# A change to a kernel

A Trainium2 kernel in raw Bass. Each change is traced through the code before it is run; then its result is given, and at the end why.

## The inputs

From the reference program:

~~~python
D_MODEL = 1024
BATCH = 1
SEQ = 1024
DEPTH = 1
DEC_BATCH = 8
DEC_SEQ = 4
PAST_LEN = 1024
PAGE_SIZE = 128
POOL_WIDTH = D_MODEL // 2
POOL_WINDOWS = (2, 4, 8, 16)
POOL_GROUP = POOL_WIDTH // len(POOL_WINDOWS)
POOL_HIST = max(POOL_WINDOWS) - 1
ATTN_WIDTH = D_MODEL - POOL_WIDTH
HEAD_DIM = 64
N_HEADS = ATTN_WIDTH // HEAD_DIM
IDX_HEADS = 4
IDX_DIM = 64
TOPK_MAX = 256
Q_BLOCK = 128
D_FF = 4 * D_MODEL
NORM_EPS = 1e-6
NEG_INF = -1e30
IN_SPLITS = (POOL_WIDTH, ATTN_WIDTH, ATTN_WIDTH, ATTN_WIDTH,
             IDX_HEADS * IDX_DIM, IDX_DIM, IDX_HEADS)
IN_WIDTH = sum(IN_SPLITS)
kernel_name = 'hymba_pool_dsa_hybrid_step'
_drawn_inputs = setup_inputs
def setup_inputs(seed: int = 0) -> dict:
    key = jax.random.key(seed)
    ks = jax.random.split(key, 20)
    n_pages = PAST_LEN // PAGE_SIZE
    n_used = DEC_BATCH * n_pages
    n_pool = (n_used * 5) // 4
    f32 = jnp.float32
    nrm = lambda k, s, sc=1.0: jax.random.normal(k, s, f32) * sc
    page_table = jax.random.permutation(ks[7], n_pool)[:n_used].reshape(DEC_BATCH, n_pages).astype(jnp.int32)
    return {
        'x_prompt': nrm(ks[0], (BATCH, SEQ, D_MODEL)),
        'x_sample': nrm(ks[1], (DEC_BATCH, DEC_SEQ, D_MODEL)),
        'cache_k': nrm(ks[2], (DEPTH, n_pool, PAGE_SIZE, N_HEADS, HEAD_DIM)),
        'cache_v': nrm(ks[3], (DEPTH, n_pool, PAGE_SIZE, N_HEADS, HEAD_DIM)),
        'cache_kidx': nrm(ks[4], (DEPTH, n_pool, PAGE_SIZE, IDX_DIM)),
        'state_pool': nrm(ks[5], (DEPTH, DEC_BATCH, POOL_HIST, POOL_WIDTH)),
        'page_table': page_table,
        'ln1': 1.0 + nrm(ks[8], (DEPTH, D_MODEL), 0.1),
        'w_in': nrm(ks[9], (DEPTH, D_MODEL, IN_WIDTH), D_MODEL ** -0.5),
        'w_pool': nrm(ks[10], (DEPTH, len(POOL_WINDOWS), POOL_GROUP, POOL_GROUP), POOL_GROUP ** -0.5),
        'pool_scale': 1.0 + nrm(ks[11], (DEPTH, POOL_WIDTH), 0.1),
        'w_out': nrm(ks[12], (DEPTH, D_MODEL, D_MODEL), D_MODEL ** -0.5),
        'ln2': 1.0 + nrm(ks[13], (DEPTH, D_MODEL), 0.1),
        'w_ff1': nrm(ks[14], (DEPTH, D_MODEL, D_FF), D_MODEL ** -0.5),
        'w_ff2': nrm(ks[15], (DEPTH, D_FF, D_MODEL), D_FF ** -0.5),
        'ln_f': 1.0 + nrm(ks[16], (D_MODEL,), 0.1),
    }
def setup_inputs(seed=0):
    import zlib
    import numpy as np
    out = dict(_drawn_inputs(seed))
    spreads = {}
    factors = {}
    for name, (base, spread) in spreads.items():
        noise = np.random.default_rng([zlib.crc32(name.encode()), seed]).standard_normal(out[name].shape)
        drawn = base * np.exp(spread * noise) if base else spread * noise
        out[name] = __import__('jax').numpy.asarray(drawn.astype(out[name].dtype))
    for name, factor in factors.items():
        out[name] = (out[name] * factor).astype(out[name].dtype)
    return out
~~~

## The kernel

This version passes the check below. Parts that the changes do not touch are left out, as marked.

~~~python
import concourse.bass as bass
from concourse import mybir
from contextlib import ExitStack
def hymba_pool_dsa_step(nc, x_prompt, x_sample, cache_k, cache_v, cache_kidx, state_pool, page_table,
                        ln1, w_in, w_pool, pool_scale, w_out, ln2, w_ff1, w_ff2, ln_f,
                        y_prompt, y_sample, k_prompt, v_prompt, kidx_prompt, pool_prompt,
                        k_sample, v_sample, kidx_sample, pool_sample):
    F = mybir.dt.float32
    R = mybir.dt.float32r
    I = mybir.dt.int32
    BF = mybir.dt.bfloat16
    U8 = mybir.dt.uint8
    ALU = mybir.AluOpType
    ACT = mybir.ActivationFunctionType
    P = 128
    NP, D = x_prompt.shape[1], x_prompt.shape[2]
    NB, TS = x_sample.shape[0], x_sample.shape[1]
    NS = NB * TS
    T = NP + NS
# ... lines 20 to 22 left out
    NPG = page_table.shape[1]
    NPOOL = cache_k.shape[1]
# ... lines 25 to 29 left out
    DFF = w_ff1.shape[2]
    EPS = 1e-6
    NEG = -1e30
    TOPK = min(256, NP // 4)
    NT = NP // P + 1
# ... lines 35 to 37 left out
    TT = [(0, 3), (3, 6), (6, 9)]
    rows = [P] * (NT - 1) + [NS]
    SK = NPG * PAGE + NS
    G = 2
# ... lines 42 to 58 left out
    FG = 4
    NG = DFF // (FG * P)
# ... lines 61 to 81 left out
    with ctx:
# ... lines 83 to 88 left out
        A_V = A_K + C4 * T * 4
# ... lines 90 to 115 left out
        XB = QB * P * 4
        xblk = [at(f"xblk{i}", A_K + i * T * 4 if i < C4 else A_V + (i - C4) * XB, [P, QB, P], F) for i in range(C4 + 1)]
        xslot = [m if m < C4 else m - C4 + 1 if m < KC - 1 else C4 for m in range(KC)]
        sqacc = at("sqacc", A_V + 2 * XB, [P, T], F)
# ... lines 120 to 200 left out
        pages = sm("pages", [1, NB * NPG], I)
        ssq = sm("ssq", [P, NT])
        nrm = sm("nrm", [P, 5, NT])
# ... lines 204 to 207 left out
        ones = at("ones", small[0], [P, P], F)
        rep_r = at("rep_r", small[0], [NS, G, P], R)
        rep = sm("rep", [NS, G, P])
# ... lines 211 to 237 left out
        bank = [ctx.enter_context(nc.psum_tensor(f"bank{b}", [P, 512], F)) for b in range(8)]
        plan, uses = {}, [0] * 8
        def take(name, b):
            plan[name] = (b, uses[b])
            uses[b] += 1
        for i in range(3):
            for k in range(KC):
                take(("xT", 1, i, k), 4 + k % 4)
        take("hist", 6)
        def plan_proj(n):
            for g in range(3):
                take(("proj", n, g), 3 * (n % 2) + g)
        def plan_rows(n):
            for i in range(3):
                take(("rows", n, i), 6 + i % 2)
        head_tiles = [(0, 0), (1, 0), (0, 1), (0, 2), (1, 1), (1, 2)]
        for q, (n, g) in enumerate(head_tiles):
            take(("proj", n, g), q % 4)
        plan_proj(2)
        plan_rows(N_KI)
        for b in range(NB):
            take(("kidxT", b), 3 + b % 2)
        for i in range(3):
            take(("ssc", i), i)
        scored = []
        for pair in range(0, len(ranked), 2):
            for h in range(IH):
                for j in ranked[pair:pair + 2]:
                    for hf, c in enumerate(range(0, P * (j + 1), 512)):
                        take(("score", j, h, hf), 5 + len(scored) % 3)
# ... lines 268 to 270 left out
        for i in range(3):
            take(("ssum", i), 3 + i % 2)
        take("utail", 7)
# ... lines 274 to 277 left out
        for c in range(C4):
            for g in range(3):
                take(("pool", c, g), 3 * (c % 2) + g)
# ... lines 281 to 286 left out
        for u, (j, c) in enumerate(units):
            for hf in range(n_half(j)):
                for e in range(2):
                    take(("qk", 2 * u + e, hf), 2 * (chunks % 2) + e)
                chunks += 1
        turns = 0
        for i, (j, h) in enumerate(heads):
            for hf in range(n_half(j)):
                take(("pT", i, hf), 4 + turns % 2)
                turns += 1
        for q in range(NU // 2):
            take(("o", q), 6 + q % 2)
        def on_act(i, hf):
            return hf == 0 or i % 2 == 0
        KM = C4
        k_tiles = [(m, g) if g < 3 else None for m in range(KM) for g in range(4)]
        v_tiles = [(m, g) for m in range(KM, KC) for g in range(3)]
        v_upto = [min(G * NPG, (8 * t + 12) // 5) for t in range(len(v_tiles))]
        for g in range(G):
            for p in range(NPG):
                for j in range(BG):
                    take(("kT", g, p, j), 3 + (BG * p + j) % 3)
            for i in range(3):
                take(("sqk", g, i), i)
        for t in range(3 * KM):
            take(("proj", N_OUT + t // 3, t % 3), 6 + t % 2)
        for g in range(G):
            for i in range(3):
                take(("spT", g, i), 3 + i)
            take(("so", g), 7 - g)
            take(("soT", g), 7 - g)
        for m in range(KM, KC):
# ... lines 319 to 325 stand in the diff
        take(("R", 0), 7)
        take(("R", 1), 7)
        take(("hs", 2), 6)
        take(("R", 2), 7)
# ... lines 330 to 334 left out
        LB = 2 + FPS * (NG - 1)
# ... lines 336 to 341 left out
        for g in range(2):
            take(("ssqy", g), 7)
            for t in range(*TT[g]):
                for i in range(2):
                    take(("yT", t, i), 4 + (2 * t + i) % 3)
        for name, b in (((6, 0), 4), ((7, 0), 5), ((8, 0), 6), ((6, 1), 0), ((7, 1), 1), ((8, 1), 2)):
            take(("yT",) + name, b)
        take(("ssqy", 2), 7)
# ... lines 350 to 429 left out
        def begin(pe, name):
            b, u = plan[name]
            if u:
                pe.wait_ge(free[b], u)
            return bank[b]
# ... lines 435 to 456 left out
        def _(sp):
            def x_rows(t):
                src = xp[t] if t < NT - 1 else xs_d
                sp.dma_start(xrow[0:rows[t], t, :], src).then_inc(s_x[t], 16)
# ... lines 461 to 467 left out
            sp.dma_start(g2[:, :], ln2[0].rearrange("(k p) -> p k", p=P), allow_slow_non_contiguous=True).then_inc(s_const, 16)
            sp.dma_start(pscale[:, :], pool_scale[0].rearrange("(k p) -> p k", p=P),
                         allow_slow_non_contiguous=True).then_inc(s_const, 16)
# ... lines 471 to 477 stand in the diff
                    w_load(sp, 2)
                for p in range(NPG):
                    pages_in(kidx_rows[:, b, p, :], cki, b, p, s_kl[b])
# ... lines 481 to 490 left out
            def unit_load(i):
                src, g, p = (ck, cv)[i // (G * NPG)], i // NPG % G, i % NPG
# ... lines 493 to 496 left out
                if PS <= i < PS + G * NPG:
                    wait_full(sp, ("kT", (i - PS) // NPG, (i - PS) % NPG, BG - 1))
                elif i >= PS:
                    sp.wait_ge(s_pv, i - PS + 1 - G * NPG)
# ... lines 501 to 516 left out
            for i in range(2 * G * NPG):
# ... lines 518 to 531 left out
            sp.wait_ge(s_pv, G * NPG)
            sp.dma_start(w_att[:, :, :], wout[:, C4:KC, :]).then_inc(s_watt, 16)
            sp.dma_start(lnfc[:, :], ln_f.rearrange("(k p) -> p k", p=P), allow_slow_non_contiguous=True).then_inc(s_lf, 16)
            def down_load(s, i, n0, back):
                n = n0 + i
                sp.wait_ge(s_wlo, n - 1 + 8 * back)
                dst = w_raw[n % 2][:, :].rearrange("p (k n) -> p k n", k=FG)
# ... lines 539 to 545 stand in the diff
                    down_load(r, i, N_FF + 2 * FG, r)
            for i in range(FG):
                down_load(NG - 1, i, N_FF + FG + 8 * (NG - 1), 0)
            for t in range(NT):
# ... lines 550 to 554 left out
        def _(pool):
# ... lines 556 to 586 left out
            for g in range(G):
# ... lines 588 to 591 left out
            pool.wait_ge(s_rep, G * H)
# ... lines 593 to 661 left out
            def pool_part(c, i):
# ... lines 663 to 682 left out
                else:
                    did(nc.gpsimd.tensor_tensor(cur[:, 16:32], cur[:, 16:32], rcnt[:, c, :], ALU.mult))
# ... lines 685 to 696 left out
            def spread(q):
                j, half = q // 2, q % 2
                pool.wait_ge(s_rd, q + 1)
                if q >= 2:
                    wait_full(pool, ("o", q - 2))
                nc.gpsimd.tensor_copy(rdenb[:, q % 2, :, :],
                                      rden[:, j % 2, 4 * half:4 * half + 4].unsqueeze(2).broadcast_to([P, 4, DH])).then_inc(s_rb, 1)
# ... lines 704 to 709 left out
            def mask_sum(j):
                v, r, n = rows_of(j)
                pool.wait_ge(s_mrk, j - ranked[0])
                nc.gpsimd.tensor_tensor(cum[0:r, 0:n], cum[0:r, 0:n], flag[0:r, 0:n], ALU.add).then_inc(s_msum, 1)
                pool.wait_ge(s_msum, j - ranked[0])
                dst = v if j < QB else smask_r[0:r, 0:n]
# ... lines 716 to 724 stand in the diff
            pool.wait_ge(s_nm, H * QB // 2)
            nc.gpsimd.memset(zq[:, :, :, :, :], 0.0).then_inc(s_zq, 1)
            pool.wait_ge(s_zq, 1)
# ... lines 728 to 737 left out
            nc.gpsimd.memset(ones[:, :], 1.0).then_inc(s_one, 1)
# ... lines 739 to 761 left out
            def step_split(n0, r, prev_down, base_):
# ... lines 763 to 765 left out
                    else:
                        last = up_last(i - 2, r, base_)
                    ff_split(block_no(n0 + i, r), last)
                for i in range(FG):
# ... lines 770 to 776 stand in the diff
            for i in range(FG):
                n = n0 + i
                pool.wait_ge(s_w[n % 2], 16 * (n // 2 + 1))
                nc.gpsimd.tensor_tensor(wl_hi[i][:, :], w_raw[n % 2][:, :], zero_w, ALU.add).then_inc(s_whi, 1)
# ... lines 781 to 786 left out
        def _(act):
            act.dma_start(pages[0:1, :], page_table.rearrange("b p -> (b p)").rearrange("(a n) -> a n", a=1)).then_inc(s_page, 16)
# ... lines 789 to 791 left out
            def squares(i):
                a, b_ = TT[i]
                for t in range(a, b_):
# ... lines 795 to 797 left out
                    nc.scalar.activation(sqjunk[t % 2][0:rows[t], :], xrow[0:rows[t], t, :], ACT.Square,
                                         accum_out=ssq[0:rows[t], t:t + 1]).then_inc(s_sq, 1)
                act.wait_ge(s_ms, i + 1)
                nc.scalar.activation(nrm[:, 1, a:b_], nrm[:, 0, a:b_], ACT.Sqrt).then_inc(s_rt, 1)
# ... lines 802 to 809 left out
            def root(name, g):
                c = slice(*TT[g])
                wait_evac(act, name)
                nc.scalar.activation(nrm[:, 1, c], nrm[:, 0, c], ACT.Sqrt).then_inc(s_rt, 1)
# ... lines 814 to 820 left out
            def rows_out(n, dst, i):
                a, b_ = TB[i]
                b = plan[("rows", n, i)][0]
                if i < 2:
                    evac(("rows", n, i), dst[:, a:b_, :], bank[b][:, :].rearrange("p (t n) -> p t n", n=P))
                else:
                    evac(("rows", n, i), dst[0:NS, NT - 1, :], bank[b][0:NS, 0:P])
# ... lines 828 to 858 left out
            for i, (a, b_) in enumerate(TB):
                name = ("rows", N_KI, i)
# ... lines 861 to 864 left out
            for i in range(3):
                wait_evac(act, ("rows", N_KI, i))
# ... lines 867 to 925 left out
            def k_rows_store(c):
                for i in range(3):
                    wait_evac(act, ("rows", N_K + c, i))
# ... lines 929 to 932 left out
            for c in range(C4):
# ... lines 934 to 937 left out
                else:
                    if c >= 2:
                        wait_full(act, ("rows", N_V + c - 2, 2))
                    proj_count(N_V + c, vchunk[:, c % 2, :], vrow[:, :, P * (c - 1):P * c])
            act.wait_ge(s_pooled, C4)
            for c in range(C4):
                if c == 0:
                    proj_count(N_K, kT[:, 0, :], vrow[:, :, P * (C4 - 1):P * C4])
                    for i in range(3):
                        wait_evac(act, ("rows", N_V + C4 - 1, i))
# ... lines 948 to 1015 left out
            def h_out(m, g):
                n, (t0, w) = N_OUT + m, TG[g]
                evac(("proj", n, g), acc[:, m, t0:t0 + w], bank[plan[("proj", n, g)][0]][:, 0:w])
# ... lines 1019 to 1023 left out
            page_out(0)
            h_out(*k_tiles[0])
            for i in range(G * NPG):
                if i + 1 < G * NPG:
# ... lines 1028 to 1035 stand in the diff
                    name = ("spT", g, i)
                    if i < 2:
                        evac(name, sprobT[:, g, 4 * i:4 * i + 4, :], bank[plan[name][0]][:, :].rearrange("p (t n) -> p t n", n=P))
                    else:
# ... lines 1040 to 1051 left out
            def h_square(x):
# ... lines 1053 to 1055 left out
                if m == 0:
                    dst = sqacc[:, t0:t0 + w]
# ... lines 1058 to 1063 left out
            def h_block(m, g):
                h_out(m, g)
# ... lines 1066 to 1075 left out
            for t, (m, g) in enumerate(v_tiles):
# ... lines 1077 to 1083 left out
                if m == KC - 1 and g == 1:
                    root(("hs", 0), 0)
                    soT_out(1)
            root(("hs", 1), 1)
# ... lines 1088 to 1092 left out
            root(("hs", 2), 2)
# ... lines 1094 to 1103 left out
                        t0, w = TG[g]
                        act.wait_ge(s_fs, q0 + q + 3 * FG * r)
                        nc.scalar.activation(hid_hi[slot][:, i, t0:t0 + w], relu[:, (q - 1) % 3, 0:w],
                                             ACT.Copy).then_inc(s_fh, 1)
# ... lines 1108 to 1114 stand in the diff
                ff_high(0, 6 * FG, 2 + FPS, 2 * r2)
            act.wait_ge(*down_done(2 + FPS * (NG - 2), 0))
            ff_high((NG - 1) % 2, 3 * FG * (NG - 1), 2 + FPS * (NG - 2), 0)
            act.wait_ge(s_lf, 16)
            def y_out(t):
# ... lines 1120 to 1123 left out
                nc.scalar.activation(dst, ps[0:rows[t], :], ACT.Identity, scale=nrm[0:rows[t], 4, t:t + 1]).then_inc(freeof(name), 1)
# ... lines 1125 to 1139 left out
            for t in range(*TT[2]):
# ... lines 1141 to 1147 left out
        def _(dve):
# ... lines 1149 to 1153 left out
            def newton(c):
                dve.wait_ge(s_rt, nms[0])
                step_rs(nc.vector.reciprocal(nrm[:, 2, c], nrm[:, 1, c]))
                step_rs(nc.vector.tensor_tensor(nrm[:, 3, c], nrm[:, 2, c], nrm[:, 2, c], ALU.mult))
                step_rs(nc.vector.tensor_tensor(nrm[:, 3, c], nrm[:, 3, c], nrm[:, 0, c], ALU.mult))
                step_rs(nc.vector.tensor_scalar(nrm[:, 3, c], nrm[:, 3, c], -0.5, 1.5, ALU.mult, ALU.add))
                step_rs(nc.vector.tensor_tensor(nrm[:, 4, c], nrm[:, 3, c], nrm[:, 2, c], ALU.mult))
            def stats(i):
                c = slice(*TT[i])
                dve.wait_ge(s_sq, TT[i][1])
                nc.vector.tensor_scalar(nrm[:, 0, c], ssq[:, c], 1.0 / D, EPS, ALU.mult, ALU.add).then_inc(s_ms, 1)
# ... lines 1165 to 1167 left out
            def scale(i):
                for t in range(*TT[i]):
                    v = xrow[0:rows[t], t, :]
                    nc.vector.tensor_scalar(v, v, nrm[0:rows[t], 4, t:t + 1], None, ALU.mult).then_inc(s_xsc, 1)
            def low(i):
                t0, w = TG[i]
                for k in range(KC):
                    name = ("xT", 1, i, k)
                    dve.wait_ge(s_hi, i * KC + k + 1)
                    nc.vector.scalar_tensor_tensor(xn_lo[:, k, t0:t0 + w], bank[plan[name][0]][:, 0:w], g1[:, k:k + 1],
                                                   xn_hi[:, k, t0:t0 + w].bitcast(F), ALU.mult,
                                                   ALU.subtract).then_inc(freeof(name), 1)
            def mean(name, g):
                ps = wait_full(dve, name)
                n = 2 if name == ("hs", 2) else 3
                if n == 2:
                    nc.vector.tensor_scalar(nrm[0:NS, 0, NT - 1:NT], ps[0:NS, 2:3], 1.0 / D, EPS, ALU.mult,
                                            ALU.add).then_inc(s_hmean, 1)
                    dve.wait_ge(s_hmean, 1)
                nc.vector.tensor_scalar(nrm[:, 0, TT[g][0]:TT[g][0] + n], ps[:, 0:n], 1.0 / D, EPS, ALU.mult,
                                        ALU.add).then_inc(freeof(name), 1)
                nms[0] += 1
            stats(0)
            scale(0)
            stats(1)
            low(0)
            scale(1)
# ... lines 1195 to 1199 left out
            for c in range(C4):
                nc.vector.tensor_scalar(rcnt[:, c, :], count16[:, :], float(2 << c), 1.0 / (2 << c),
                                        ALU.min, ALU.mult).then_inc(s_rc, 1)
# ... lines 1203 to 1206 left out
            for c in range(C4):
                nc.vector.tensor_scalar(pscale[:, c:c + 1], pscale[:, c:c + 1], 1.0 / (2 << c), None, ALU.mult).then_inc(s_psc, 1)
# ... lines 1209 to 1217 left out
            for i in range(3):
                wait_evac(dve, ("rows", N_KI, i))
# ... lines 1220 to 1224 left out
            def sample_relu():
                dve.wait_ge(s_ws, IH * 16)
                for i in range(3):
# ... lines 1228 to 1233 left out
                    nc.vector.tensor_scalar(dst, src, 0.0, ws[:, 0:1], ALU.max, ALU.mult).then_inc(free[i], 1)
            relus = [0]
            def scores_sum(entries):
                for j, h, hf, c, w in entries:
                    name = ("score", j, h, hf)
                    dst = score[:, moff[j] + c:moff[j] + c + w]
                    if h == 0:
                        ps = wait_full(dve, name)
                        nc.vector.tensor_scalar(dst, ps[:, 0:w], 0.0, wq[:, j, 0:1], ALU.max, ALU.mult).then_inc(freeof(name), 1)
                    else:
# ... lines 1244 to 1246 left out
                        nc.vector.scalar_tensor_tensor(dst, bank[plan[name][0]][:, 0:w], wq[:, j, h:h + 1], dst,
                                                       ALU.mult, ALU.add).then_inc(freeof(name), 1)
# ... lines 1249 to 1270 left out
            step(nc.vector.tensor_tensor(lim[:, :], sgn[:, :], c_a[:, :], ALU.mult))
            after(0)
            step(nc.vector.tensor_tensor(lim[:, :], lim[:, :], c_b[:, :], ALU.add))
            step(nc.vector.tensor_scalar(sgn[:, :], sgn[:, :], 2.0, -1.0, ALU.mult, ALU.add))
            after(0)
            for i in range(NR - 1, -1, -1):
                v, r, n = rows_of(search[i])
                step(nc.vector.tensor_scalar(v, v, sgn[0:r, i:i + 1], None, ALU.mult))
                if i == ND:
                    after(0)
                    nc.vector.tensor_scalar(lack[:, :], sgn[:, :], 0.0, None, ALU.mult).then_inc(s_cand, 1)
# ... lines 1282 to 1284 left out
            def search_round(it):
# ... lines 1286 to 1300 left out
                nc.vector.tensor_scalar(delta[:, :], lack[:, :], 0.5 if it < ROUNDS - 1 else 0.0, bit, ALU.add,
                                        ALU.mult).then_inc(s_bs, 1)
# ... lines 1303 to 1311 left out
            step(nc.vector.scalar_tensor_tensor(thr[:, a_cols], th[:, a_cols], 1.5 * 2.0 ** -24, th[:, a_cols], ALU.mult, ALU.add))
            for i in range(ND, NR):
                v, r, n = rows_of(search[i])
                step(nc.vector.tensor_scalar(lim[:, i:i + 1], lim[:, i:i + 1], float(n - 1), 0.5, ALU.add, ALU.mult))
# ... lines 1316 to 1324 left out
            step(nc.vector.tensor_tensor(thr[:, a_cols], thr[:, a_cols], lack[:, a_cols], ALU.mult))
# ... lines 1326 to 1329 left out
            step(nc.vector.tensor_tensor(thr[:, :], thr[:, :], sgn[:, :], ALU.mult))
            for i, j in enumerate(search):
                v, r, n = rows_of(j)
                step(nc.vector.tensor_scalar(v, v, sgn[0:r, i:i + 1], None, ALU.mult))
            dve.wait_ge(s_pooled, C4)
            dve.wait_ge(s_pst, (NB + 2) * 16)
            def mask(j, part):
# ... lines 1337 to 1348 left out
                if part == 2 and j > ranked[0]:
                    nc.vector.scalar_tensor_tensor(cum[0:r, 0:n], cum[0:r, 0:n], need[0:r, i:i + 1], eq[0:r, 0:n],
                                                   ALU.is_le, ALU.mult).then_inc(s_mrk, 1)
# ... lines 1352 to 1356 left out
                if part == 4:
                    nc.vector.tensor_scalar(v, cum[0:r, 0:n], -NEG, NEG, ALU.mult, ALU.add).then_inc(s_mask, 1)
# ... lines 1359 to 1374 left out
            def logits(u):
# ... lines 1376 to 1378 left out
                for hf in range(n_half(j)):
                    w = min(512, P * (j + 1) - 512 * hf)
                    m = moff[j] + 512 * hf
                    for i in (2 * u, 2 * u + 1):
# ... lines 1383 to 1386 left out
                        if hf == n_half(j) - 1:
                            for k in range(n_half(j)):
                                wait_evac(dve, ("qk", i, k))
                            if n_half(j) == 2:
                                nc.vector.tensor_scalar(nmx[:, i % 4:i % 4 + 1], mx[:, i % 4, 0:1], mx[:, i % 4, 1:2],
                                                        -DH ** -0.5, ALU.max, ALU.mult).then_inc(s_nm, 1)
                            else:
                                nc.vector.tensor_scalar(nmx[:, i % 4:i % 4 + 1], mx[:, i % 4, 0:1], -DH ** -0.5, None,
                                                        ALU.mult).then_inc(s_nm, 1)
# ... lines 1396 to 1410 left out
            def o_norm(q):
# ... lines 1412 to 1415 left out
                nc.vector.tensor_tensor(onorm[:, q % 2, :, :], v[:, :, 0, :], onorm[:, q % 2, :, :], ALU.mult).then_inc(freeof(name), 1)
# ... lines 1417 to 1431 left out
            def s_logits(g):
# ... lines 1433 to 1440 left out
                nc.vector.tensor_scalar(nmx[:, g:g + 1], mx[:, 2 + g, 0:1], -DH ** -0.5, None, ALU.mult).then_inc(s_nm, 1)
# ... lines 1442 to 1448 left out
            for i in range(G * NPG):
# ... lines 1450 to 1453 left out
            for g in range(G):
# ... lines 1455 to 1461 left out
            def s_norm(g):
# ... lines 1463 to 1465 left out
                nc.vector.tensor_scalar(sorow[:, :], ps[:, :], rden[:, g, 0:1], None, ALU.mult).then_inc(freeof(("so", g)), 1)
            def h_add(x):
# ... lines 1468 to 1473 left out
                v = sqacc[:, t0:t0 + w]
# ... lines 1475 to 1479 left out
            def h_low(g):
                t0, w = TG[g]
                for k in range(KC):
                    dve.wait_ge(s_nh, KC * g + k + 1)
                    nc.vector.scalar_tensor_tensor(hn_lo[:, k, t0:t0 + w], acc[:, k, t0:t0 + w], g2[:, k:k + 1],
                                                   hn_hi[:, k, t0:t0 + w].bitcast(F), ALU.mult, ALU.subtract).then_inc(s_nl, 1)
            def root_columns(g):
                if g:
                    wait_full(dve, ("R", g - 1))
                nc.vector.tensor_copy(rootb[:, :, :], nrm[:, 4, slice(*TT[g])].unsqueeze(2).broadcast_to([P, 3, P])).then_inc(s_hb, 1)
            for t, (m, g) in enumerate(v_tiles):
# ... lines 1491 to 1493 left out
                if v_upto[t] == G * NPG and v_upto[t - 1] < G * NPG:
# ... lines 1495 to 1497 left out
                if m == KC - 1 and g == 1:
                    mean(("hs", 0), 0)
                    newton(slice(*TT[0]))
                    root_columns(0)
            mean(("hs", 1), 1)
            newton(slice(*TT[1]))
# ... lines 1504 to 1511 left out
            nc.vector.tensor_reduce(sqacc[:, NP:T], sqs[:, :, :].rearrange("p k t -> p t k"), mybir.AxisListType.X,
# ... lines 1513 to 1515 left out
            mean(("hs", 2), 2)
            newton(slice(*TT[2]))
# ... lines 1518 to 1520 left out
            def ff_low(slot, q0, base_, r, tiles=[(i, g) for i in range(FG) for g in range(3)]):
                for q in range(len(tiles) + 1):
                    if q < len(tiles):
# ... lines 1524 to 1528 left out
                        nc.vector.scalar_tensor_tensor(relu[:, q % 3, 0:w], bank[b][:, 0:w], 0.0, rstd_b[g][:, :],
                                                       ALU.max, ALU.mult).then_inc(free[b], 1)
# ... lines 1531 to 1536 left out
            def ff_sum(base_, r):
                for m in range(KC):
                    for g, (t0, w) in enumerate(TG):
                        b = 3 * (m % 2) + g
                        dve.wait_ge(full[b], ff_base[b] + base_ + m // 2 + 1 + FPS * r)
# ... lines 1542 to 1548 stand in the diff
                ff_sum(4 + FPS, 2 * r2)
            ff_low((NG - 1) % 2, 3 * FG * (NG - 1), 2 + FPS * (NG - 2), 0)
            ff_sum(4 + FPS * (NG - 2), 0)
            def y_add(q):
# ... lines 1553 to 1559 left out
            def y_out(t):
                name = ("yT", t, 1)
                ps = wait_full(dve, name)
                dst = yrow[:, t, 512:D] if t < NT - 1 else ysrow[:, 512:D]
                nc.vector.tensor_scalar(dst, ps[0:rows[t], :], nrm[0:rows[t], 4, t:t + 1], None, ALU.mult).then_inc(freeof(name), 1)
            for q, (g, i, m) in enumerate(last_tiles):
# ... lines 1566 to 1573 left out
                if g and e == 2:
                    mean(("ssqy", g - 1), g - 1)
                    newton(slice(*TT[g - 1]))
            y_add(len(last_tiles) - 1)
            mean(("ssqy", 2), 2)
            newton(slice(*TT[2]))
            for t in range(*TT[2]):
                y_out(t)
        @block.tensor
        def _(pe):
            pe.wait_ge(s_ident, 6 + IH)
            def mm(out, lhsT, rhs, start, stop):
                return nc.tensor.matmul(out, lhsT, rhs, start=start, stop=stop)
            def norm_T(i):
                a, b_ = TT[i]
                pe.wait_ge(s_xsc, b_)
                for k in range(KC):
                    ps = begin(pe, ("xT", 1, i, k))
                    for t in range(a, b_):
                        last = nc.tensor.transpose(ps[:, P * (t - a):P * (t - a) + rows[t]],
                                                   xrow[0:rows[t], t, P * k:P * k + P], ident[0:rows[t], 0:rows[t]])
                    last.then_inc(fullof(("xT", 1, i, k)), 1)
            def three(ps, a_hi, a_lo, b_hi, b_lo, first, end):
                mm(ps, a_hi, b_hi, first, False)
                mm(ps, a_hi, b_lo, False, False)
                return mm(ps, a_lo, b_hi, False, end)
            def proj_tile(n, g, by_k=False):
# ... lines 1601 to 1603 left out
                ps = begin(pe, ("proj", n, g))
# ... lines 1605 to 1616 left out
            def to_rows(n, src, i):
# ... lines 1618 to 1621 left out
                ps = begin(pe, ("rows", n, i))
                for t in range(a, b_):
                    last = nc.tensor.transpose(ps[0:rows[t], P * (t - a):P * (t - a) + P],
                                               src[:, P * t:P * t + rows[t]], ident[:, :])
                last.then_inc(fullof(("rows", n, i)), 1)
# ... lines 1627 to 1634 left out
            ps = begin(pe, "hist")
# ... lines 1636 to 1642 left out
            def kidx_T(b):
                ps = begin(pe, ("kidxT", b))
# ... lines 1645 to 1649 left out
            def sample_pages(b):
                if b == 0:
                    for i in range(2):
                        begin(pe, ("ssc", i))
                for h in range(IH):
                    for i in range(2):
                        r = slice(DI * i, DI * i + DI)
                        last = mm(bank[i][NS * h:NS * h + NS, :], zqi[r, i, h, NS * b:NS * b + NS], kidxT[r, b % 2, :],
# ... lines 1658 to 1660 left out
            def sample_own(b):
                if b == 0:
                    begin(pe, ("ssc", 2))
                for h in range(IH):
                    last = mm(bank[2][NS * h:NS * h + NS, 0:NS], zqi[0:DI, 0, h, NS * b:NS * b + NS], qiT[0:DI, 2, NP:T],
# ... lines 1666 to 1668 left out
            def prompt_scores(entries):
                for j, h, hf, c, w in entries:
                    name = ("score", j, h, hf)
                    ps = begin(pe, name)
                    t0 = P * j - RT
                    mm(ps[:, 0:w], qst[:, 0, h, t0:t0 + P], kst[:, c:c + w], True, False)
                    mm(ps[:, 0:w], qst[:, 1, h, t0:t0 + P], kst[:, c:c + w], False, True).then_inc(fullof(name), 1)
# ... lines 1676 to 1699 left out
            for i in range(3):
                w = 512 if i < 2 else NS
                ps = begin(pe, ("ssum", i))
                mm(ps[0:NS, 0:w], hsum[:, :], srel[:, 512 * i:512 * i + w], True, True).then_inc(fullof(("ssum", i)), 1)
# ... lines 1704 to 1718 left out
            for c in range(C4):
                pe.wait_ge(s_pooled, c + 1)
                for g, (t0, w) in enumerate(TG):
                    name = ("pool", c, g)
                    ps = begin(pe, name)
                    mm(ps[:, 0:w], wpool[:, c, :], pooled[:, c, t0:t0 + w], True, True).then_inc(fullof(name), 1)
# ... lines 1725 to 1734 left out
            def p_T(i):
                j, h = heads[i]
                pe.wait_ge(s_exp, i + 1)
                for hf in range(n_half(j)):
                    ps = begin(pe, ("pT", i, hf))
# ... lines 1740 to 1743 left out
            def pv(u):
                j, c = units[u]
                name = ("o", u // 2)
                ps = begin(pe, name) if c % 2 == 0 else bank[plan[name][0]]
# ... lines 1748 to 1751 left out
                for k in range(j + 1):
                    for e in range(2):
                        h = 2 * c + e
                        last = mm(ps[DH * e:DH * e + DH, c0:c0 + P], vrow[:, k, DH * h:DH * h + DH],
# ... lines 1756 to 1768 left out
            for i in range(3):
                wait_evac(pe, ("rows", N_V + C4 - 1, i))
# ... lines 1771 to 1786 left out
            pe.wait_ge(s_rep, G * H + 1)
            pe.wait_ge(s_mask, NR)
            def page_T(i):
                g, p = i // NPG, i % NPG
                pe.wait_ge(s_pg[i % PS], 16 * BG * (i // PS + 1))
                for j in range(BG):
                    ps = begin(pe, ("kT", g, p, j))
# ... lines 1794 to 1796 left out
            def sqk(i):
                g, p = i // NPG, i % NPG
                b = p // 4
                if p % 4 == 0:
                    begin(pe, ("sqk", g, b))
                c0 = PAGE * (p % 4)
                mm(bank[b][:, c0:c0 + PAGE], rep_r[:, g, :], smask_r[0:NS, PAGE * p:PAGE * p + PAGE], True, False)
                for c in range(C4):
                    for j in range(BG):
                        if c == 0:
                            wait_evac(pe, ("kT", g, p, j))
                        last = mm(bank[b][HQ * j:HQ * j + HQ, c0:c0 + PAGE],
# ... lines 1809 to 1812 left out
                if p == NPG - 1:
                    begin(pe, ("sqk", g, 2))
                    mm(bank[2][:, 0:NS], rep_r[:, g, :], smask_r[0:NS, NPG * PAGE:SK], True, False)
                    for c in range(C4):
                        for j in range(BG):
                            last = mm(bank[2][HQ * j:HQ * j + HQ, 0:NS],
# ... lines 1819 to 1821 left out
            def sp_T(g):
                pe.wait_ge(s_exp, len(heads) + g + 1)
                for i in range(3):
                    ps = begin(pe, ("spT", g, i))
# ... lines 1826 to 1830 left out
            def s_pv_(i):
# ... lines 1832 to 1836 left out
                ps = begin(pe, name) if p == 0 else bank[plan[name][0]]
                v = G * NPG + i
                pe.wait_ge(s_pg[v % PS], 16 * BG * (v // PS + 1))
                for j in range(BG):
                    last = mm(ps[HQ * j:HQ * j + HQ, :], sprobT[:, g, p, HQ * j:HQ * j + HQ], page[v % PS][:, j, :],
                              p == 0, False)
                last.then_inc(s_pv, 1)
                if p == NPG - 1:
                    for j in range(BG):
                        last = mm(ps[HQ * j:HQ * j + HQ, :], sprobT[0:NS, g, NPG, HQ * j:HQ * j + HQ],
                                  vrow[0:NS, NT - 1, :], False, True)
                    last.then_inc(fullof(name), 1)
            def so_T(g):
                wait_evac(pe, ("so", g))
                ps = begin(pe, ("soT", g))
# ... lines 1852 to 1854 left out
            def out_tile(m, g, part):
# ... lines 1856 to 1860 left out
                if part == 0:
                    begin(pe, ("proj", n, g))
                    pe.wait_ge(s_xb[xi], 32 if C4 <= m < KC - 1 else 16)
                    a, b_ = TT[g]
# ... lines 1865 to 1869 left out
                if part == 1 and g == 2:
                    mm(ps[:, NP - t0:w], wh[:, 0, :], cc_hi[:, 0, NP:T], False, False)
                for k in range(C4, KC) if part == 0 else range(C4):
                    h = NP - t0 if part == 1 and g == 2 and k == 0 else w
                    mm(ps[:, 0:h], wh[:, k, :], cc_hi[:, k, t0:t0 + h], False, False)
                    mm(ps[:, 0:w], wh[:, k, :], cc_lo[:, k, t0:t0 + w], False, False)
                    last = mm(ps[:, 0:w], wl[:, k, :], cc_hi[:, k, t0:t0 + w], False, k == C4 - 1)
                if part == 1:
                    last.then_inc(fullof(("proj", n, g)), 1)
            def h_sums(g):
                ps = begin(pe, ("hs", g))
                pe.wait_ge(s_one, 1)
                pe.wait_ge(s_sqa, sq_adds.index((KC - 1, g)) + (1 if g < 2 else 2))
                for t in range(*TT[g]):
                    last = mm(ps[0:rows[t], t - 3 * g:t - 3 * g + 1], sqacc[:, P * t:P * t + rows[t]], ones[:, 0:1], True, True)
                last.then_inc(fullof(("hs", g)), 1)
            def root_T(g):
                ps = begin(pe, ("R", g))
                pe.wait_ge(s_hb, g + 1)
                for t in range(*TT[g]):
                    c0 = P * (t - 3 * g)
                    last = nc.tensor.transpose(ps[:, c0:c0 + rows[t]], rootb[0:rows[t], t - 3 * g, :],
                                               ident[0:rows[t], 0:rows[t]])
# ... lines 1893 to 1899 stand in the diff
            page_T(0)
            k_tile(0)
            for i in range(G * NPG):
# ... lines 1903 to 1910 stand in the diff
                out_tile(m, g, 1)
                if t == 0:
                    sp_T(1)
                if t == 6:
# ... lines 1915 to 1924 left out
            def sample_out():
                wait_evac(pe, ("soT", G - 1))
                pe.wait_ge(s_watt, 16)
                for i in range(2):
                    ps = begin(pe, ("smp", i))
                    for c in range(C4):
                        last = mm(ps[NS * c:NS * c + NS, :], sampT[:, c, :], w_att[:, c, 512 * i:512 * i + 512], True, True)
                    last.then_inc(fullof(("smp", i)), 1)
            def sample_out_T():
# ... lines 1934 to 1936 left out
                ps = begin(pe, "smpT")
# ... lines 1938 to 1940 left out
                for k in range(KC):
                    last = mm(ps[:, NS * k:NS * k + NS], smp_sb[:, P * k:P * k + P], hsum[:, :], False, k == KC - 1)
# ... lines 1943 to 1973 left out
            for i, g in first_tiles:
                pe.wait_ge(s_wlo, N_FF + i + 1)
                if i == 0:
                    pe.wait_ge(s_nl, KC * (g + 1))
                up_tile(N_FF + i, i, g, 0, 0)
                if (i, g) == (0, 0):
                    sample_out()
# ... lines 1981 to 1993 stand in the diff
                down(1, N_FF + 2 * FG + 8, 4 + FPS, 2, 2 * r2)
            n0 = N_FF + FG + 8 * (NG - 2)
            up(n0, 2 + FPS * (NG - 2), 0)
            down((NG - 2) % 2, n0 + FG, 4 + FPS * (NG - 2), NG - 1, 0)
            def y_sums(g):
                ps = begin(pe, ("ssqy", g))
                pe.wait_ge(s_ypad, 1)
                pe.wait_ge(s_ysa, (KC - 1) * (g + 1))
                for t in range(*TT[g]):
                    last = mm(ps[:, t - 3 * g:t - 3 * g + 1], ysq[:, P * t:P * t + P], ones[:, 0:1], True, True)
                last.then_inc(fullof(("ssqy", g)), 1)
            def y_T(t, i):
                ps = begin(pe, ("yT", t, i))
                pe.wait_ge(s_yg, KC * (t // 3) + 4 * i + 4)
                for k in range(4):
                    last = nc.tensor.transpose(ps[0:rows[t], P * k:P * k + P], ygT[:, 4 * i + k, P * t:P * t + rows[t]],
                                               ident[:, :])
                last.then_inc(fullof(("yT", t, i)), 1)
            n0 = N_FF + FG + 8 * (NG - 1)
            slot = (NG - 1) % 2
            pe.wait_ge(s_fl, 3 * FG * NG)
# ... lines 2015 to 2029 left out
            for t in range(*TT[2]):
# ... lines 2031 to 2060 left out
~~~

## The check

Each version is built for the chip and then run in the instruction-level simulator with its race detector on. The run must end, and the outputs must be finite and agree with the reference within bounds. A version can fail by a data race, a semaphore race, a deadlock, NaN or inf, wrong values, a read of memory that it has not written, or a refusal by the build. The simulator fills memory that was never written with NaN and refuses most reads of bytes that still belong to an earlier tile.

## Change 1, to the kernel above

~~~diff
--- before.py
+++ after.py
@@ -319,7 +319,7 @@
             for g in range(3):
                 take(("proj", N_OUT + m, g), 3 * (m % 2) + g)
         take(("hs", 0), 7)
-        take(("hs", 1), 7)
+        take(("hs", 1), 6)
         take(("smp", 0), 6)
         take(("smp", 1), 7)
         take("smpT", 6)
@@ -471,7 +471,7 @@
             sp.dma_start(wpool[:, :, :], w_pool[0].rearrange("g c d -> c g d")).then_inc(s_const, 16)
             sp.wait_ge(s_page, 16)
             def pages_in(dst, src, b, p, sem_):
-                r = sp.value_load(pages[0:1, b * NPG + p:b * NPG + p + 1], min_val=0, max_val=NPOOL - 1)
+                r = sp.value_load(pages[0:1, b * NPG + p:b * NPG + p + 1])
                 sp.dma_start(dst, src[bass.ds(r, 1)].rearrange("o t d -> (o t) d")).then_inc(sem_, 16)
             for b in range(NB):
                 if b == 2:
@@ -539,7 +539,7 @@
                 sp.dma_start(dst, wf2[s, i]).then_inc(s_w[n % 2], 16)
             for i in range(2, FG):
                 up_load(0, i, N_FF, 0)
-            with sp.Fori(0, NG - 1) as r:
+            for r in range(NG - 1):
                 for i in range(FG):
                     up_load(r + 1, i, N_FF + FG, r)
                 for i in range(FG):
@@ -716,9 +716,9 @@
                 nc.gpsimd.tensor_scalar(dst, cum[0:r, 0:n], -NEG, NEG, ALU.mult, ALU.add).then_inc(s_mask, 1)
             def rows_half(q0, q1):
                 for q in range(q0, q1):
+                    spread(q)
                     if q % 2 == 1 and q // 2 + ranked[0] + 1 <= QB:
                         mask_sum(q // 2 + ranked[0] + 1)
-                    spread(q)
                     if q >= 1:
                         o_low(q - 1)
             rows_half(0, QB + 2)
@@ -770,7 +770,7 @@
                     last = up_last(i + 2, r, base_) if i < 2 else down_last(i - 2, r, base_ + 2)
                     ff_split(block_no(n0 + FG + i, r), last)
             step_split(N_FF + FG, 0, [up_last(2, 0, 0), up_last(3, 0, 0)], 2)
-            with pool.Fori(0, NG - 2) as r:
+            for r in range(NG - 2):
                 step_split(N_FF + FG + 8, r, [down_last(2, r, 4), down_last(3, r, 4)], 2 + FPS)
             n0 = N_FF + FG + 8 * (NG - 1)
             pool.wait_ge(full[5], ff_base[5] + LB - 2)
@@ -1028,8 +1028,8 @@
                     page_out(i + 1)
                 if i == NPG:
                     s_exp_(0)
-                if i and k_tiles[i]:
-                    h_out(*k_tiles[i])
+                if i + 1 < G * NPG and k_tiles[i + 1]:
+                    h_out(*k_tiles[i + 1])
             s_exp_(1)
             def spT_out(g):
                 for i in (0, 2):
@@ -1108,7 +1108,7 @@
             def down_done(base_, r):
                 return full[5], ff_base[5] + base_ + FPS * r
             ff_high(0, 0, 0, 0, first_tiles)
-            with act.Fori(0, (NG - 2) // 2) as r2:
+            for r2 in range((NG - 2) // 2):
                 act.wait_ge(full[5], ff_base[5] + 2 + 2 * FPS * r2)
                 ff_high(1, 3 * FG, 2, 2 * r2)
                 act.wait_ge(*down_done(2 + FPS, 2 * r2))
@@ -1542,7 +1542,7 @@
                         v = acc[:, m, t0:t0 + w]
                         nc.vector.tensor_tensor(v, bank[b][:, 0:w], v, ALU.add).then_inc(free[b], 1)
             ff_low(0, 0, 0, 0, first_tiles)
-            with dve.Fori(0, (NG - 2) // 2) as r2:
+            for r2 in range((NG - 2) // 2):
                 ff_low(1, 3 * FG, 2, 2 * r2)
                 ff_sum(4, 2 * r2)
                 ff_low(0, 6 * FG, 2 + FPS, 2 * r2)
@@ -1893,7 +1893,7 @@
                 last.then_inc(fullof(("R", g)), 1)
             pe.wait_ge(s_zq, 1 + 2 * C4)
             def k_tile(i):
-                if k_tiles[i]:
+                if i < G * NPG and k_tiles[i]:
                     pe.wait_ge(s_olo, 2 * min(TT[k_tiles[i][1]][1], QB))
                     out_tile(*k_tiles[i], 0)
                     out_tile(*k_tiles[i], 1)
@@ -1903,8 +1903,7 @@
                 if i + 1 < G * NPG:
                     page_T(i + 1)
                 sqk(i)
-                if i:
-                    k_tile(i)
+                k_tile(i + 1)
             sp_T(0)
             for t, (m, g) in enumerate(v_tiles[:-2]):
                 out_tile(m, g, 0)
@@ -1981,13 +1980,12 @@
                 if (i, g) == (0, 1):
                     sample_out_T()
                     root_T(0)
-                if (i, g) == (1, 0):
+                if (i, g) == (1, 1):
                     root_T(1)
-                if (i, g) == (1, 1):
                     h_sums(2)
                 if (i, g) == (0, 2):
                     root_T(2)
-            with pe.Fori(0, (NG - 2) // 2) as r2:
+            for r2 in range((NG - 2) // 2):
                 up(N_FF + FG, 2, 2 * r2)
                 down(0, N_FF + 2 * FG, 4, 1, 2 * r2)
                 up(N_FF + FG + 8, 2 + FPS, 2 * r2)
~~~

### Trace

1. Hunks in order.
 - Plan: `("hs", 1)` moves from PSUM bank 7 to bank 6, so use numbers on `full`/`free` 6 and 7 change.
 - SP `pages_in`: `value_load` loses `min_val=0, max_val=NPOOL - 1`.
 - SP, Pool, Act, DVE and PE: five `Fori` loops of the feed-forward become `range`; `w_raw`, `s_w`, `s_wlo` and banks 0 to 5 are touched.
 - Pool `rows_half`: `spread(q)` now precedes `mask_sum`; `s_rd`, `s_rb`, `s_mrk`, `s_msum`, `s_mask`, `cum`.
 - Act page loop: `h_out` uses `k_tiles[i + 1]` instead of `k_tiles[i]`.
 - PE: `k_tile` gains `i < G * NPG`, and `k_tile(i + 1)` follows `sqk(i)`.
 - PE first tiles: `root_T(1)` moves from after (1,0) to after (1,1), just before `h_sums(2)`.

2. Bank 6 after the plan edit. In take order its uses up to hs(2) end with: a proj of the k tiles, so(1), soT(1), hs(1), smp(0), smpT, hs(2). Bank 7, up to R(2): so(0), soT(0), hs(0), smp(1), R(0), R(1), R(2). `take` numbers uses, `begin` waits `free[b] >= u`, and `freeof`, `fullof` and `wait_evac` go by name, so the numbers follow the plan. The printed PE order is `sample_out` after (0,0) (smp 0, smp 1), then `sample_out_T` and `root_T(0)` after (0,1), then `root_T(1)`, `h_sums(2)`, `root_T(2)`. Both banks see their takes in order from smp onward.

3. Does hs(1) in bank 6 collide with soT(1)? `begin` makes PE wait until soT(1) is evacuated. Act does `root(("hs", 0), 0)` and then `soT_out(1)` before `root(("hs", 1), 1)`, so Act does not wait on hs(1) before freeing soT(1). `soT_out(1)` needs `so_T(1)` issued on PE ahead of `h_sums(1)`. Those two calls lie in lines 1915 to 1924, which are left out. DVE frees hs(1) in `mean(("hs", 1), 1)`, and smp(0) waits for that free. The Trainium skill's PSUM page reports a collision when two engines touch one bank and quadrant together; `pe.wait_ge(free[b], u)` keeps PE out until the reader has completed.

4. Could `free[6]` be met by a different increment? soT(1) is freed by Act and hs(1) by DVE, but DVE's read waits on full of hs(1), which follows PE's wait for the soT(1) free. The increments are chained.

5. `value_load` without bounds. The register still comes from `pages[0:1, b * NPG + p:...]`, which Act loads and SP waits for with `s_page` at 16. The values are a permutation of n_pool = 80, in 0 to 79, inside `cache_kidx`'s 80 pages. The address at run time is unchanged. Whether a default range upsets `bass.ds(r, 1)` is builder behaviour that no printed line settles.

6. Unrolled loops. NG = 4096 / 512 = 8. SP ran r = 0 to 6 and `range(NG - 1)` gives 0 to 6; Pool 0 to 5; Act, DVE and PE 0 to 2. The printed sync arguments are linear in r: `n - 1 + 8 * back` with back = 0, 3 and 6 is n-1, n+23 and n+47; `ff_base[5] + 2 + 2 * FPS * r2` likewise. Integers already enter these helpers: `down_load(NG - 1, i, ..., 0)`, `step_split(N_FF + FG, 0, ...)`, `ff_sum(..., 0)`. Buffers go by `n % 2` of a static n, and an eight-block trip keeps the parity. All five engines change together, so counts agree: same instructions, same increments.

7. PE first tiles. The placements require (0,1) before (1,0), since R(0) precedes R(1) on bank 7. Does putting R(1) after (1,1) starve anything? `up_tile` (1,1) waits weight block 1 on `s_wlo`. Up tiles fill 12 places and down tiles 24, over banks 0 to 5, so the first four need no relu of the same group to free a bank if the hidden bank choice is round-robin. DVE's `root_columns(1)` waits R(0), already issued. `root_columns(2)` waits R(1), which is issued before hs(2), and DVE's `mean(("hs", 2), 2)` is not needed by R(1). `h_sums(2)` waits `s_sqa`, fed by the smpT path after (0,1). Deferral by one tile closes no cycle on the printed lines.

8. k tiles. KM = 4, so `k_tiles` has 16 entries, with None at 3, 7, 11 and 15. PE now emits `k_tile(0)`, then after `sqk(0)` tile 1, after `sqk(2)` nothing, after `sqk(3)` tile 4, after `sqk(13)` tile 14, after `sqk(14)` nothing, and after `sqk(15)` `k_tile(16)`, where `i < G * NPG` is false and indexing is skipped. Act emits `h_out` 0, 1, 2, 4, ..., 14 with its own guard. Both visit 12 tiles in the same order, t = 0 to 11 alternating banks 6 and 7.

9. Is there a cycle between Act and PE? In trip i PE does `page_T(i+1)`, `sqk(i)`, tile i+1; Act does `page_out(i+1)`, then `h_out(i+1)`. `sqk(i)` needs kT of page i, and Act evacuates its part of that page in its trip i-1 (page 0 before the loop). First trip: `page_T(1)`, Act evacuates its part of page 1, PE `sqk(0)`, tile 1, Act `h_out` tile 1. Trip 8: Act enters `s_exp_(0)` before `h_out(9)`, needing group 0 logits; `sqk(7)` was issued in trip 7. Last: `s_exp_(1)` follows `sqk(15)`. Closed for these two engines. Tile 4 now precedes `page_T(5)`. If SP queued that tile's weight behind a page load waiting on page 5, it would stall; lines 518 to 531 are left out. The operand waits themselves (`s_xb[xi]`, `s_olo`) are kept.

10. Pool order. q = 1 formerly did `mask_sum(3)` then `spread(1)` if ranked[0] = 2; now `spread(1)` first waits `s_rd` for 2. Does that need mask 3? Block 0's logits use block 0's mask, and mask 3 feeds block 3. The middle trip q = 5 does `spread(5)` for block 2 before `mask_sum(5)`; q = 11 does block 5 before `mask_sum(8)`. The data lead is three blocks. The remaining route is DVE's in-order queue: if DVE waited on `s_msum` or `s_mask` for the `mask_sum` of trip q before issuing reciprocal q, a cycle would form. DVE's mask waits and the `s_rd` increments are in left-out lines. `mask_sum` keeps its own `s_mrk` and `s_msum` waits, so the move makes no race: `spread` writes `rdenb` and `mask_sum` touches `cum`, distinct buffers.

11. Weighing. No printed line gives a certain fault. The riskiest points are `spread` ahead of `mask_sum` (a possible deadlock through DVE's queue), then the earlier k tile against SP's load order, then the unbounded `value_load`. The riskiest new access is hs(1) in bank 6, closed by `pe.wait_ge(free[b], u)`. The forecast is a pass, with deadlock the main alternative.

Verdict before the run: it passes the check (chance of passing: 69 in 100).

### Result

The version passed the check. It also gave the right result on a Trainium2 chip.

## Why change 1 passed

A near version failed with a data race:

~~~text
PsumBankConflict: PSUM bank conflict (core 0): DVE READ(bank7) and the earlier PE WRITE(bank7) both use PSUM bank 7, partitions 0-31, and nothing orders them: the earlier instruction is PE instruction #3770 and engine DVE is only synchronized with PE instructions through #3736.
Prior Instruction I-12219 :  PE Matmult out=[dt.float32@bank7_set+6:[[512, 128], [1, 1]]] in=[dt.float32@ones_152_set:[[128, 128], [1, 1]], dt.float32@sqacc_73_set+640:[[1056, 128], [1, 128]]] start_tensor_calc=True stop_tensor_calc=True tile_size=(128, 128) tile_position=(0, 0)  update:S[bank7_full]++1
[cut]
~~~

From that version to this one:

~~~diff
--- before.py
+++ after.py
@@ -320,5 +320,5 @@
                 take(("proj", N_OUT + m, g), 3 * (m % 2) + g)
         take(("hs", 0), 7)
-        take(("hs", 1), 7)
+        take(("hs", 1), 6)
         take(("smp", 0), 6)
         take(("smp", 1), 7)
@@ -1181,10 +1181,9 @@
                 ps = wait_full(dve, name)
                 n = 2 if name == ("hs", 2) else 3
-                o = 4 if name == ("hs", 1) else 0
                 if n == 2:
                     nc.vector.tensor_scalar(nrm[0:NS, 0, NT - 1:NT], ps[0:NS, 2:3], 1.0 / D, EPS, ALU.mult,
                                             ALU.add).then_inc(s_hmean, 1)
                     dve.wait_ge(s_hmean, 1)
-                nc.vector.tensor_scalar(nrm[:, 0, TT[g][0]:TT[g][0] + n], ps[:, o:o + n], 1.0 / D, EPS, ALU.mult,
+                nc.vector.tensor_scalar(nrm[:, 0, TT[g][0]:TT[g][0] + n], ps[:, 0:n], 1.0 / D, EPS, ALU.mult,
                                         ALU.add).then_inc(freeof(name), 1)
                 nms[0] += 1
@@ -1879,10 +1878,9 @@
                     last.then_inc(fullof(("proj", n, g)), 1)
             def h_sums(g):
-                ps = bank[7] if g == 1 else begin(pe, ("hs", g))
-                o = 4 if g == 1 else 0
+                ps = begin(pe, ("hs", g))
                 pe.wait_ge(s_one, 1)
                 pe.wait_ge(s_sqa, sq_adds.index((KC - 1, g)) + (1 if g < 2 else 2))
                 for t in range(*TT[g]):
-                    last = mm(ps[0:rows[t], o + t - 3 * g:o + t - 3 * g + 1], sqacc[:, P * t:P * t + rows[t]], ones[:, 0:1], True, True)
+                    last = mm(ps[0:rows[t], t - 3 * g:t - 3 * g + 1], sqacc[:, P * t:P * t + rows[t]], ones[:, 0:1], True, True)
                 last.then_inc(fullof(("hs", g)), 1)
             def root_T(g):
~~~

The place most easily broken is `h_sums(1)`, whose matmuls write while DVE may still read the `hs(0)` sums. Here `take(("hs", 1), 6)` puts them in bank 6, and `ps = begin(pe, ("hs", g))` waits on `free[6]` until `soT(1)`, the previous user, has been evacuated. DVE's `mean(("hs", 0), 0)` reads bank 7, so the two may overlap. `smp(0)`, next in bank 6, waits in turn for the free that `mean(("hs", 1), 1)` gives.

The near version kept `hs(1)` in bank 7 and took `ps = bank[7]` for g == 1, with no `free` wait, relying on column offset 4. The message's PE write is `bank7` + 6 with `sqacc` + 640: 640 = 128 × 5, so t = 5 and the column is 4 + 5 - 3 = 6. DVE was synchronized only through PE #3736, not #3770. Its read is likely the `hs(0)` read in `mean`; the message does not name that instruction. Disjoint columns do not help: the message and the Trainium skill's PSUM page both judge by bank and partitions, and the page says that such a collision raises a hardware error on the chip. The kernel before the change also used bank 7 for `hs(1)`, but there `begin` made PE wait for DVE's free of `hs(0)`.

The trace in hindsight. The forecast was right. Steps 2 to 4 decided it: they followed bank 6 through `begin`, `free` and the free by `mean`. Step 7 is false in "The placements require (0,1) before (1,0)": `root_T(1)` now stands under `(i, g) == (1, 1)`, so only (0,1) before (1,1) is required; the quoted order belonged to the old placement. Its "one tile" deferral and round-robin banks rested on left-out lines. Step 3's place for `so_T(1)`, step 9's load order and step 10's DVE mask waits were left out too, and said so. The pass settles the open doubts: `spread` first does not deadlock, the earlier k tiles do not stall on loads, and `value_load` without bounds builds and runs.

To carry over. When a result moves to another PSUM bank, or a bank wait is dropped, check that the writer still waits for the last reader of that whole bank; separate columns of one bank do not replace the wait.
